# Attention, gating and recurrence branches merged, then routed experts and norm

A Trainium2 kernel in raw Bass, and a series of changes to it. Each change is traced through the code, then its result is given.

Five engine streams run side by side and are ordered only by named semaphores. The sync engine loads weight blocks into rotating raw buffers, the scalar engine copies each into `w_hi`, gpsimd or the vector engine subtracts to give `w_lo`, and the tensor engine adds three partial products into PSUM. In the pair loop the attention steps of one pair are interleaved with the projections of the next. After routing, rows are scattered into the DRAM tensor `slots`, expert tiles are computed in loops that store their results back into `slots`, and gpsimd gathers two rows per token. The vector engine forms the weighted sum with `x_rows`, normalises it, and the sync engine stores the output.

## The inputs

The reference program's inputs, by name, type and shape:

~~~text
x: float32 [1, 512, 1024]
norm1_g: float32 [1, 1024]
w_in: float32 [1, 1024, 6656]
b_gate: float32 [1, 3, 1024]
rel_bias: float32 [1, 8, 257]
sgu_norm_g: float32 [1, 512]
sgu_w: float32 [1, 4, 128, 128]
sgu_b: float32 [1, 4, 128]
conv_w: float32 [1, 4, 512]
conv_b: float32 [1, 512]
rg_wa: float32 [1, 8, 64, 64]
rg_ba: float32 [1, 512]
rg_wx: float32 [1, 8, 64, 64]
rg_bx: float32 [1, 512]
rg_lambda: float32 [1, 512]
w_branch: float32 [1, 3, 512, 1024]
w_out: float32 [1, 1024, 1024]
norm2_g: float32 [1, 1024]
router_grp_w: float32 [1, 1024, 4]
router_grp_b: float32 [1, 4]
router_exp_w: float32 [1, 1024, 16]
router_exp_b: float32 [1, 16]
exp_w_gate: float32 [1, 16, 1024, 512]
exp_w_up: float32 [1, 16, 1024, 512]
exp_w_down: float32 [1, 16, 512, 1024]
final_norm_g: float32 [1024]
~~~

## The kernel

This version passes the check below. Parts that the changes do not touch are left out, as marked.

~~~python
from collections import namedtuple
from contextlib import ExitStack
import concourse.bass as bass
from concourse import mybir
F32 = mybir.dt.float32
F32R = mybir.dt.float32r
BF16 = mybir.dt.bfloat16
I32 = mybir.dt.int32
ALU = mybir.AluOpType
ACT = mybir.ActivationFunctionType
AX = mybir.AxisListType
P = 128
TOK = 512
NT = TOK // P
D = 1024
KD = D // P
AW = 512
HEADS = 8
DH = AW // HEADS
CHUNK = 64
NPAIR = AW // P
CLIP = 128
LRU_C = 8.0
CONV = 4
NG = 4
EPG = 4
NE = NG * EPG
DE = D // 2
EPS = 1e-6
NEG = -1e30
Q0, K0, V0, U0, SV0, XG0, XR0, GL0 = (AW * i for i in range(8))
HI_SLOTS = 4
RAW_MIX = 4
AHEAD = 3
PER_PAIR = 5
PER_OUT = 9
B_SV = 0
B_V = 4
B_PAIR = 8
B_GATE = B_PAIR + PER_PAIR * NPAIR
B_OUT = B_GATE + PER_OUT * NPAIR
B_EXP = B_OUT + 8
PER_TILE = 12
PAIRED = 14
XR, KK, QQ, UU, XG = range(PER_PAIR)
BRANCH_ORDER = (2, 1, 0)
PAR_LAM, PAR_CB, PAR_BA, PAR_BX, PAR_CW, PAR_GATE = (NPAIR * n for n in (0, 1, 2, 3, 4, 8))
N_PAR = PAR_GATE + 3 * KD
OVER = 7
MAX_TILES = NE + OVER
SLOT_TILES = MAX_TILES + 1
def on_pool(r):
    return r < 4 or r % 3 == 1
LO_DVE_0 = 32
def pool_before(r):
    return sum(on_pool(x) for x in range(r))
def build(nc, a, out):
    slots = nc.dram_tensor("slots", [SLOT_TILES * P, D], F32, kind="Internal").ap()
    toep = nc.dram_tensor("toep", [HEADS, P, 3 * P], F32, kind="Internal").ap()
# ... lines 60 to 64 left out
    with ctx:
        def sem(name):
            return ctx.enter_context(nc.semaphore(name))
        def psum(name, shape, dt=F32):
            return ctx.enter_context(nc.psum_tensor(name, shape, dt))
        def sb(stack, name, shape, dt=F32):
            return stack.enter_context(nc.sbuf_tensor(name, shape, dt))
# ... lines 72 to 84 left out
        AREA_A, AREA_B = 30 * 256, 34 * 256
# ... lines 86 to 131 left out
            xT_hi = sb(s2, "xT_hi", [P, KD, P], F32R)
            xT_lo = sb(s2, "xT_lo", [P, KD, P], F32R)
            hT_hi = sb(s2, "hT_hi", [P, DE // P, P], F32R)
            hT_lo = sb(s2, "hT_lo", [P, DE // P, P], F32R)
            silu = sb(s2, "silu", [P, DE])
            hid = sb(s2, "hid", [P, DE])
            y_tile = sb(s2, "y_tile", [P, D])
            raw_c = sb(s2, "raw_c", [P, 4, 1024])
        with ExitStack() as s3:
            sb(s3, "pad_a3", [P, AREA_A])
            raw_mg = sb(s3, "raw_mg", [P, 8, 1024])
        gate_buf = raw[:, 4:6, :].rearrange("p a (b n) -> p (a b) n", n=TOK)
        def turned_x(t):
            return ps[:, 2 * t:2 * t + 2, :].rearrange("p a (b n) -> p (a b) n", n=P)
        def macc_of(k):
            return gate_buf[:, 3, :] if k % 2 == 0 else macc[:, 0, :]
        def y_lo(t):
            return raw_mg[:, t, :]
        def y_hi(t):
            return raw_mg[:, 4 + t, :] if t < 3 else raw[:, 0, :]
        ps = psum("ps", [P, 8, 512])
        S = {n: sem(n) for n in (
            "x0_sq_done x0_stat x0_rstd x0_norm x0_turned xn_hi_done xn_done "
            "hi_act lo_pool lo_dve w_used taken "
            "ident_done consts_pool consts_dve zero_done zeros_stored "
            "g1_in chan_in diag_in sgu_in relb_in toep_rev toep_out bias_in bias_done route_in g2_in "
            "sgu_raw sguT_ps sguT_done mask_done sv_sq sv_stat sv_rstd sv_done sp_exp sp_done conv_done gates_ps gates_done "
            "decay_done mult_in mult_done aux_taken c_mid b_mid ch bh c_ready b_ready mix_ps "
            "scores_ps biased exped inv_done normed probsT_ps probsT_done out_ps a_hi a_ready "
            "gate_ready wb_taken macc_done mg_hi_done mg_done x_again x2_ps x2_done x2_sq x2_stat x2_rstd xn2_done "
            "xn2T_ps xn2T_done logits_ps gexp_in gexp_done eexp_done picked counts_ps routed scattered tab "
            "x_even_in x_odd_in xT_ps xT_hi_done xT_done silu_done hid_done hT_ps hT_hi_done hT_done y_act y_dve y_even_stored y_odd_stored y_last_stored before_last_stored all_stored "
            "y_sum y_sq y_stat y_rstd y_norm y_out dve_chain").split()}
        raw_in = [sem(f"raw_in{s}") for s in range(RAW_MIX)]
        even_in = [sem(f"even_in{s}") for s in range(PER_TILE)]
        odd_in = [sem(f"odd_in{s}") for s in range(PER_TILE)]
        x0_in = [sem(f"x0_in{s}") for s in range(NT)]
        got_in = [[sem(f"got{k}_in{t}") for t in range(NT)] for k in range(2)]
        even_buf = ([raw_a[:, n, :] for n in range(3)] + [raw_c[:, n, :] for n in range(4)] + [raw[:, 4, :]]
                    + [raw_mg[:, 7, :], macc[:, :, :].rearrange("p a n -> p (a n)")] + [xn2T[:, n, :] for n in range(2)])
        odd_buf = [raw[:, n, :] for n in (5, 0, 1, 2, 3)] + [raw_mg[:, n, :] for n in range(7)]
        EVEN, ODD = (even_buf, even_in), (odd_buf, odd_in)
        def raw_buf(b):
            return raw[:, b % RAW_MIX, :] if b < B_EXP else even_buf[b - B_EXP]
        def landed(eng, b):
            if b < B_EXP:
                eng.wait_ge(raw_in[b % RAW_MIX], 16 * (b // RAW_MIX + 1))
            else:
                eng.wait_ge(even_in[b - B_EXP], 16)
        x_even, x_odd, y_even, y_odd = (xn2[:, n, :] for n in range(4))
        At = namedtuple("At", "i here here_count then then_count x x_in x_count y y_free y_count")
        def at_even(q):
            return At(2 * q, EVEN, 16 * q + 16, ODD, 16 * q + 16, x_odd, S["x_odd_in"], 16 * q + 16,
                      y_odd, S["y_odd_stored"], 16 * q)
        def at_odd(q):
            return At(2 * q + 1, ODD, 16 * q + 16, EVEN, 16 * q + 32, x_even, S["x_even_in"], 16 * q + 32,
                      y_even, S["y_even_stored"], 16 * q + 16)
        def at_last(n):
            count = 16 * (PAIRED // 2)
            return At(n + (PAIRED - 1), EVEN, n * 16 + count, EVEN, n * 16 + (count + 16),
                      x_even, S["x_even_in"], n * 16 + (count + 16), y_tile[:, :], S["y_last_stored"], n * 16)
        def loop_block(i, r):
            return i * PER_TILE + (B_EXP + 8 + r - PER_TILE)
        def place(at, r):
            (bufs, sems), count = (at.here, at.here_count) if r < PER_TILE else (at.then, at.then_count)
            return bufs[r % PER_TILE], sems[r % PER_TILE], count
        POOL_TILE = pool_before(8 + PER_TILE) - pool_before(8)
        DVE_TILE = PER_TILE - POOL_TILE
        def lo_wait(eng, b):
            if b < B_EXP:
                eng.wait_ge(S["lo_pool"], b + 1)
            elif on_pool(b - B_EXP):
                eng.wait_ge(S["lo_pool"], B_EXP + pool_before(b - B_EXP + 1))
            else:
                eng.wait_ge(S["lo_dve"], LO_DVE_0 + b - B_EXP + 1 - pool_before(b - B_EXP + 1))
        def lo_wait_loop(eng, i, r):
            tile = r // PER_TILE
            c = 8 + r % PER_TILE
            if on_pool(c):
                eng.wait_ge(S["lo_pool"], i * POOL_TILE + (B_EXP + pool_before(c + 1) + (tile - 1) * POOL_TILE))
            else:
                eng.wait_ge(S["lo_dve"],
                            i * DVE_TILE + (LO_DVE_0 + c + 1 - pool_before(c + 1) + (tile - 1) * DVE_TILE))
        def split_hi(b):
            landed(nc.scalar, b)
            if b >= HI_SLOTS:
                nc.scalar.wait_ge(S["w_used"], b - HI_SLOTS + 1)
            nc.scalar.activation(w_hi[:, b % HI_SLOTS, :], raw_buf(b), ACT.Copy)\
                .then_inc(S["hi_act"], 1)
        def split_hi_loop(at, r):
            buf, landed_in, count = place(at, r)
            nc.scalar.wait_ge(landed_in, count)
            nc.scalar.wait_ge(S["w_used"], loop_block(at.i, r) - (HI_SLOTS - 1))
            nc.scalar.activation(w_hi[:, (8 + r) % HI_SLOTS, :], buf, ACT.Copy).then_inc(S["hi_act"], 1)
        def split_lo(eng, b):
            eng.wait_ge(S["hi_act"], b + 1)
            eng.tensor_tensor(w_lo[:, b % HI_SLOTS, :], raw_buf(b),
                              w_hi[:, b % HI_SLOTS, :].bitcast(F32), ALU.subtract)\
               .then_inc(S["lo_pool"] if b < B_EXP or on_pool(b - B_EXP) else S["lo_dve"], 1)
        def split_lo_loop(eng, at, r):
            eng.wait_ge(S["hi_act"], loop_block(at.i, r) + 1)
            eng.tensor_tensor(w_lo[:, (8 + r) % HI_SLOTS, :], place(at, r)[0],
                              w_hi[:, (8 + r) % HI_SLOTS, :].bitcast(F32), ALU.subtract)\
               .then_inc(S["lo_pool"] if on_pool(8 + r) else S["lo_dve"], 1)
        def pair_block(j, r):
            return B_PAIR + PER_PAIR * j + r
        def out_block(m, r):
            return B_GATE + PER_OUT * m + r
        block = ctx.enter_context(nc.Block())
        @block.sync
        def _(sp):
            def rows2(w, k0, c0):
                return w[k0 * P:(k0 + 2) * P, c0:c0 + 512].rearrange("(k p) n -> p k n", p=P)
            def load(b, src, n_k):
                if b >= RAW_MIX:
                    lo_wait(sp, b - RAW_MIX)
                sp.dma_start(raw_buf(b).rearrange("p (k n) -> p k n", k=n_k), src).then_inc(raw_in[b % RAW_MIX], 16)
            def load_block(places, r, src):
                bufs, sems = places
                sp.dma_start(bufs[r].rearrange("p (k n) -> p k n", k=2), src).then_inc(sems[r], 16)
            def tile_source(e, before, r):
                if r < 4:
                    return rows2(w_g[e], 2 * r, 0)
                if r < 8:
                    return rows2(w_u[e], 2 * (r - 4), 0)
                return rows2(w_d[before], 2 * (r % 2), 512 * ((r - 8) // 2))
# ... lines 258 to 263 left out
            def cols(c0):
                return w_in[:, c0:c0 + P].rearrange("(k p) n -> p k n", p=P)
            sp.wait_ge(S["zero_done"], 1)
            for j in range(NPAIR):
                for r, c0 in enumerate((XR0, K0, Q0, U0, XG0)):
                    load(pair_block(j, r), cols(c0 + j * P), KD)
                for n in range(j * SLOT_TILES // NPAIR, (j + 1) * SLOT_TILES // NPAIR):
                    sp.dma_start(slots[n * P:(n + 1) * P, :], raw[:, 4, :]).then_inc(S["zeros_stored"], 16)
            for m in range(NPAIR):
                if m == 2:
# ... lines 274 to 285 left out
            for r in range(8):
                if r == 3:
                    sp.wait_ge(S["w_used"], B_OUT)
                if r == 7:
                    sp.wait_ge(S["mg_done"], KD)
# ... lines 291 to 299 left out
            sp.wait_ge(S["logits_ps"], NT)
            def load_rows(k, dst, landed_in, turned):
                if turned is not None:
                    sp.wait_ge(S["xT_ps"], turned)
                sp.dma_start(dst, slots[bass.ds(k * P, P), :]).then_inc(landed_in, 16)
            def rows_after(i, places):
                if places is EVEN:
                    load_rows(i + 1, x_odd, S["x_odd_in"], i)
                else:
                    load_rows(i + 1, x_even, S["x_even_in"], i)
# ... lines 310 to 340 left out
            for r in range(4):
                lo_wait_loop(sp, n_last + (PAIRED - 1), r - PER_TILE)
                load_block(EVEN, r, tile_source(last, last, 8 + r))
            for t in range(NT):
                sp.wait_ge(S["y_norm"], t + 1)
                sp.dma_start(out[0, t * P:(t + 1) * P, :], y_lo(t)).then_inc(S["y_out"], 16)
            sp.wait_ge(S["y_out"], 16 * NT)
        @block.gpsimd
        def _(pool):
# ... lines 350 to 361 left out
            pool.wait_ge(S["toep_rev"], 2)
            pool.dma_start(toep, probs[0:HEADS, 0, 0:3 * P].unsqueeze(1).to_broadcast([HEADS, P, 3 * P])).then_inc(S["toep_out"], 16)
            pool.wait_ge(S["toep_out"], 16)
            pool.dma_start(bias[:, :, :], bass.AP(toep.tensor, P - 1, [[3 * P - 1, P], [3 * P * P, HEADS], [1, 2 * P]]))\
# ... lines 366 to 371 left out
                    pool.memset(bias[0:CHUNK, :, 3 * CHUNK:4 * CHUNK], NEG).then_inc(S["bias_done"], 1)
                    pool.wait_ge(S["sguT_done"], 1)
                    pool.affine_select(out=sgu_wT[:, :, :], in_=sgu_wT[:, :, :], compare_op=ALU.is_ge, fill=0.0,
                                       base=0, pattern=[[0, 4], [1, P]], channel_multiplier=-1)\
                        .then_inc(S["mask_done"], 1)
            for t in range(NT):
                pool.wait_ge(S["sv_stat"], t + 1)
                pool.tensor_tensor(stat[:, 3, t:t + 1], stat[:, 2, t:t + 1], minus_half[:, :], ALU.pow)\
                    .then_inc(S["sv_rstd"], 1)
            def normalise(jp, u):
                n = 8 * jp + u
                w = P * (u % NT + 1)
                pool.wait_ge(S["inv_done"], n + 1)
                pool.tensor_scalar(probs[:, n % 2, 0:w], probs[:, n % 2, 0:w], att[:, n % 2, 2:3], None,
                                   ALU.mult).then_inc(S["normed"], 1)
            for j in range(NPAIR):
                for r in range(PER_PAIR):
                    split_lo(pool, pair_block(j, r) + AHEAD)
                    for n in range(3 * r, 3 * r + 3):
                        if j > 0 and n < 8:
                            normalise(j - 1, n)
            for m in range(NPAIR):
                n = 0
                for r in range(PER_OUT):
                    b = out_block(m, r)
                    split_lo(pool, b + AHEAD)
                    if m == 0:
                        for _ in range(2 if r % 3 == 2 else 3):
                            if n < 8:
                                normalise(NPAIR - 1, n)
                            n += 1
            for b in range(B_OUT + AHEAD, B_EXP):
                split_lo(pool, b)
            pool.memset(tri[:, :, :], 1.0).then_inc(S["consts_pool"], 1)
            pool.wait_ge(S["consts_pool"], 2)
            pool.affine_select(out=tri[:, 0, :], in_=tri[:, 0, :], compare_op=ALU.is_gt, fill=0.0, base=0,
                               pattern=[[1, P]], channel_multiplier=-1).then_inc(S["consts_pool"], 1)
            for r, (base, pattern) in enumerate((
                    (NG, [[0, NT], [-1, NG]]), (NE, [[0, NT], [-1, NE]]),
                    (0, [[P, NE]]), (0, [[1, 8]]), (0, [[1, NE]]))):
# ... lines 412 to 426 left out
            for t in range(NT):
                for k in range(2):
                    pool.indirect_dma_start(
                        slots, bass.IndirectOffsetOnAxis(ap=slot_idx[:, 2 * t + k:2 * t + k + 1], axis=0),
                        xn2[:, t, :], None).then_inc(S["scattered"], 16)
            for r in range(AHEAD, 8 + AHEAD):
                if r < 8:
# ... lines 434 to 438 left out
            def tile(at):
                for r in range(PER_TILE):
                    if on_pool(8 + r + AHEAD):
                        split_lo_loop(pool, at, r + AHEAD)
            tile(at_odd(0))
            with pool.Fori(1, PAIRED // 2) as q:
                tile(at_even(q))
                tile(at_odd(q))
            pool.wait_ge(S["tab"], 1)
            n_last = pool.value_load(tile_table[0:1, 0:1], min_val=NE - PAIRED + 1, max_val=MAX_TILES - PAIRED + 1)
            tiles = n_last + (PAIRED - 1)
            with pool.Fori(1, n_last) as n:
                tile(at_last(n))
            if on_pool(8 + AHEAD):
                split_lo_loop(pool, at_last(n_last), AHEAD)
            def gather(k, dst, t):
                pool.indirect_dma_start(
                    dst, None, slots,
                    bass.IndirectOffsetOnAxis(ap=slot_idx[:, 2 * t + k:2 * t + k + 1], axis=0))\
                    .then_inc(got_in[k][t], 16)
            pool.wait_ge(S["before_last_stored"], 1)
            for t in range(NT):
                gather(0, y_lo(t), t)
            pool.wait_ge(S["all_stored"], 1)
            for t in range(NT):
                gather(1, y_hi(t), t)
            for t in range(NT):
                pool.wait_ge(S["y_stat"], t + 1)
                pool.tensor_tensor(stat[:, 7, t:t + 1], stat[:, 6, t:t + 1], minus_half[:, :], ALU.pow)\
                    .then_inc(S["y_rstd"], 1)
        @block.scalar
        def _(act):
            act.dma_start(g1_rows[:, :], a["norm1_g"][0:1, :].broadcast_to([P, D])).then_inc(S["g1_in"], 16)
            act.dma_start(probs[0:HEADS, 1, 0:2 * CLIP + 1], a["rel_bias"][0]).then_inc(S["relb_in"], 16)
            act.dma_start(sgu_g_sb[:, :], a["sgu_norm_g"][0:1, :].broadcast_to([P, AW])).then_inc(S["sgu_in"], 16)
            act.dma_start(sgu_b_sb[:, :, :].rearrange("p g t -> p (g t)"),
# ... lines 475 to 509 left out
            for t in range(NT):
# ... lines 511 to 515 left out
                act.activation(gx[:, :], sv_rows[:, t, :], ACT.Square, accum_out=stat[:, 2, t:t + 1])\
                   .then_inc(S["sv_sq"], 1)
            act.wait_ge(S["w_used"], B_PAIR)
            for t in range(NT):
                act.activation(v_rows[:, t, :], ps[:, 4 + t, :], ACT.Copy).then_inc(S["taken"], 1)
            def exps(n):
                w = P * (n % NT + 1)
                act.wait_ge(S["biased"], n + 1)
                act.activation(probs[:, n % 2, 0:w], probs[:, n % 2, 0:w], ACT.Exp, bias=att[:, n % 2, 0:1],
                               accum_out=att[:, n % 2, 1:2]).then_inc(S["exped"], 1)
            def take_probsT(n):
                w = P * (n % NT + 1)
                act.wait_ge(S["probsT_ps"], n + 1)
                if n >= 1:
                    act.wait_ge(S["out_ps"], n)
                act.activation(probsT[:, 0:w], ps[:, 6, 0:w], ACT.Copy).then_inc(S["probsT_done"], 1)
            def attention(jp, u):
                if 3 <= u < 11:
                    take_probsT(8 * jp + u - 3)
                if u < 8:
                    exps(8 * jp + u)
            def a_out_hi(jp):
                act.wait_ge(S["out_ps"], 8 * (jp + 1))
                act.activation(br_hi[:, 0, jp, :], ps[:, 7, :], ACT.Copy).then_inc(S["a_hi"], 1)
            def take(b, dst, func):
                act.wait_ge(S["w_used"], b + 1)
                act.activation(dst, ps[:, b % 2, :], func).then_inc(S["taken"], 1)
            def c_hi(j):
                act.wait_ge(S["c_mid"], j + 1)
                act.activation(br_hi[:, 2, j, :], gx[:, :], ACT.Copy).then_inc(S["ch"], 1)
            def b_hi(j):
                act.wait_ge(S["b_mid"], j + 1)
                act.activation(br_hi[:, 1, j, :], gu[:, :], ACT.Copy).then_inc(S["bh"], 1)
# ... lines 549 to 605 left out
            def mg_hi_part(k):
                act.wait_ge(S["macc_done"], k + 1)
                act.activation(mg_hi[:, k, :], macc_of(k), ACT.Copy).then_inc(S["mg_hi_done"], 1)
# ... lines 609 to 668 left out
            def xT_hi_part(n):
                act.wait_ge(S["xT_ps"], n)
                act.activation(xT_hi[:, :, :].rearrange("p k n -> p (k n)"),
                               ps[:, 3:5, :].rearrange("p a n -> p (a n)"), ACT.Copy)\
                   .then_inc(S["xT_hi_done"], 1)
            def silu_part(used):
                act.wait_ge(S["w_used"], used)
                act.activation(silu[:, :], ps[:, 0, :], ACT.Silu).then_inc(S["silu_done"], 1)
            def hT_hi_part(n):
                act.wait_ge(S["hT_ps"], n)
                act.activation(hT_hi[:, :, :].rearrange("p k n -> p (k n)"), ps[:, 2, :], ACT.Copy)\
                   .then_inc(S["hT_hi_done"], 1)
            def y_part(used, at):
                n = at.i
                act.wait_ge(S["w_used"], used)
                act.wait_ge(at.y_free, at.y_count)
                act.activation(at.y[:, 0:512], ps[:, 5, :], ACT.Copy).then_inc(S["y_act"], 1)
                act.wait_ge(S["y_act"], n + 1)
                act.wait_ge(S["y_dve"], n + 1)
                act.dma_start(slots[bass.ds((n - 1) * P, P), :], at.y).then_inc(at.y_free, 16)
            for name in ("y_even_stored", "y_odd_stored", "y_last_stored"):
                act.sem_inc(S[name], 16)
# ... lines 691 to 702 left out
            def tile(at):
                i = at.i
                for r in range(PER_TILE):
                    split_hi_loop(at, r + AHEAD)
                    if r == 4:
                        act.wait_ge(S["hid_done"], i)
                        silu_part(loop_block(i, 4))
                    if r == 5:
                        hT_hi_part(i)
                    if r == 9:
                        xT_hi_part(i + 2)
                y_part(loop_block(i, PER_TILE), at)
            tile(at_odd(0))
            with act.Fori(1, PAIRED // 2) as q:
                tile(at_even(q))
                tile(at_odd(q))
            act.wait_ge(S["tab"], 1)
            n_last = act.value_load(tile_table[0:1, 0:1], min_val=NE - PAIRED + 1, max_val=MAX_TILES - PAIRED + 1)
            tiles = n_last + (PAIRED - 1)
            with act.Fori(1, n_last) as n:
                tile(at_last(n))
            hT_hi_part(tiles)
            split_hi_loop(at_last(n_last), AHEAD)
            act.wait_ge(S["y_even_stored"], 16 * (PAIRED // 2 + 1))
            act.wait_ge(S["y_odd_stored"], 16 * (PAIRED // 2))
            act.wait_ge(S["y_last_stored"], n_last * 16)
            act.sem_inc(S["before_last_stored"], 1)
            y_part(loop_block(tiles, 4), at_last(n_last))
            act.wait_ge(S["y_last_stored"], n_last * 16 + 16)
            act.sem_inc(S["all_stored"], 1)
            for t in range(NT):
                act.wait_ge(S["y_sum"], NT + t + 1)
                if t > 0:
                    act.wait_ge(S["y_sq"], t)
                act.activation(xn2[:, 0, :], y_lo(t), ACT.Square, accum_out=stat[:, 6, t:t + 1])\
                   .then_inc(S["y_sq"], 1)
        @block.tensor
        def _(pe):
            def three(dst, hi_l, lo_l, hi_r, lo_r, start, stop):
                pe.matmul(dst, hi_l, hi_r, start=start, stop=False)
                pe.matmul(dst, hi_l, lo_r, start=False, stop=False)
                return pe.matmul(dst, lo_l, hi_r, start=False, stop=stop)
            def w(b, part):
                return (w_hi, w_lo)[part][:, b % HI_SLOTS, :]
# ... lines 747 to 774 left out
            def cols_piece(b, bank, ks):
                for k in ks:
                    mm = three(ps[:, bank, :], w(b, 0)[:, k * P:(k + 1) * P], w(b, 1)[:, k * P:(k + 1) * P],
                               xn_hi[:, k, :], xn_lo[:, k, :], k == 0, k == KD - 1)
                if ks[-1] == KD - 1:
                    mm.then_inc(S["w_used"], 1)
            PIECES = ((0, 1, 2), (3, 4, 5), (6, 7))
            def scores(n):
# ... lines 783 to 787 left out
                if u == 0:
                    pe.wait_ge(S["taken"], pair_block(jp, QQ) + 1)
                if n >= 2:
                    pe.wait_ge(S["biased"], n - 1)
                pe.matmul(ps[:, 4 + n % 2, 0:(i + 1) * P], qT[hp, jp % 2, i * P:(i + 1) * P],
                          kT[hp, jp % 2, 0:(i + 1) * P], start=True, stop=True).then_inc(S["scores_ps"], 1)
            def turn_probs(n):
                i = n % NT
                pe.wait_ge(S["normed"], n + 1)
                if n >= 1:
                    pe.wait_ge(S["probsT_done"], n)
# ... lines 799 to 802 left out
            def times_v(n):
# ... lines 804 to 806 left out
                if u == 0 and jp > 0:
                    pe.wait_ge(S["a_ready"], jp)
                for kt in range(i + 1):
                    mm = pe.matmul(ps[DH * h:DH * (h + 1), 7, i * P:(i + 1) * P],
                                   v_rows[:, kt, (2 * jp + h) * DH:(2 * jp + h + 1) * DH],
                                   probsT[:, kt * P:(kt + 1) * P], start=(kt == 0), stop=(kt == i))
                mm.then_inc(S["out_ps"], 1)
            def attention(jp, u):
                if u < 8:
                    scores(8 * jp + u)
                if 3 <= u < 11:
                    times_v(8 * jp + u - 3)
                if 2 <= u < 10:
                    turn_probs(8 * jp + u - 2)
            for j in range(NPAIR):
                for r in range(PER_PAIR):
                    b = pair_block(j, r)
                    lo_wait(pe, b)
                    pe.wait_ge(S["taken"], b - 1 if b >= B_PAIR + 2 else 4)
                    for piece, ks in enumerate(PIECES):
                        cols_piece(b, b % 2, ks)
                        if j > 0:
                            attention(j - 1, 3 * r + piece)
                        if r == QQ and piece == 1:
                            pe.wait_ge(S["conv_done"], j + 1)
                            pe.wait_ge(S["diag_in"], 64)
                            if j > 0:
                                pe.wait_ge(S["b_mid"], j)
                            pe.matmul(ps[:, 2, :], wa_diag[:, j, :], conv[:, :], start=True, stop=True)\
                              .then_inc(S["gates_ps"], 1)
                            pe.matmul(ps[:, 3, :], wx_diag[:, j, :], conv[:, :], start=True, stop=True)\
                              .then_inc(S["gates_ps"], 1)
                        if r == XG and piece == 0:
# ... lines 840 to 884 left out
            def logits(t):
                if t == 0:
                    pe.wait_ge(S["route_in"], 80)
                pe.wait_ge(S["xn2T_done"], t + 1)
                for k in range(KD):
                    mm = pe.matmul(ps[:, 0, t * 32:t * 32 + NG + NE], xn2T[:, t % 2, k * P:(k + 1) * P],
                                   router_w[:, k, :], start=(k == 0), stop=(k == KD - 1))
                mm.then_inc(S["logits_ps"], 1)
            def turn_xn2(t):
                pe.wait_ge(S["xn2_done"], t + 1)
                if t >= 2:
                    pe.wait_ge(S["xn2T_done"], t - 1)
                for k in range(KD):
                    mm = pe.transpose(ps[:, 4 + 2 * (t % 2) + k // 4, (k % 4) * P:(k % 4 + 1) * P],
                                      xn2[:, t, k * P:(k + 1) * P], ident[:, :])
                mm.then_inc(S["xn2T_ps"], 1)
# ... lines 901 to 931 left out
            def turn_x(rows, landed_in, count):
                pe.wait_ge(landed_in, count)
                for k in range(KD):
                    mm = pe.transpose(ps[:, 3 + k // 4, (k % 4) * P:(k % 4 + 1) * P],
                                      rows[:, k * P:(k + 1) * P], ident[:, :])
                mm.then_inc(S["xT_ps"], 1)
            def turn_h(n):
                pe.wait_ge(S["hid_done"], n)
                for k in range(DE // P):
                    mm = pe.transpose(ps[:, 2, k * P:(k + 1) * P], hid[:, k * P:(k + 1) * P], ident[:, :])
                mm.then_inc(S["hT_ps"], 1)
            def expert_block(slot, bank, k0, n_k, hi, lo):
                for kk in range(2):
                    k = k0 + kk
                    mm = three(ps[:, bank, :], hi[:, k, :], lo[:, k, :],
                               w_hi[:, slot, kk * 512:(kk + 1) * 512], w_lo[:, slot, kk * 512:(kk + 1) * 512],
                               k == 0, k == n_k - 1)
                mm.then_inc(S["w_used"], 1)
# ... lines 950 to 955 left out
            def tile(at):
                i = at.i
                for r in range(PER_TILE):
                    if r == 0:
                        pe.wait_ge(S["xT_done"], i + 1)
                        pe.wait_ge(S["silu_done"], i)
                    if r == 4:
                        turn_h(i)
                    if r == 8:
                        turn_x(at.x, at.x_in, at.x_count)
                        pe.wait_ge(S["hT_done"], i)
                    lo_wait_loop(pe, i, r)
                    slot = (8 + r) % HI_SLOTS
                    if r < 8:
                        expert_block(slot, r // 4, 2 * (r % 4), KD, xT_hi, xT_lo)
                    else:
                        expert_block(slot, 5 + (r - 8) // 2, 2 * (r % 2), DE // P, hT_hi, hT_lo)
# ... lines 973 to 981 left out
            turn_h(tiles)
            pe.wait_ge(S["hT_done"], tiles)
            pe.wait_ge(S["y_act"], tiles)
            pe.wait_ge(S["y_dve"], tiles)
            for r in range(4):
                lo_wait_loop(pe, tiles, r)
                expert_block((8 + r) % HI_SLOTS, 5 + r // 2, 2 * (r % 2), DE // P, hT_hi, hT_lo)
        @block.vector
        def _(dve):
            chained = [0]
            def link(ins):
                chained[0] += 1
                ins.then_inc(S["dve_chain"], 1)
                dve.wait_ge(S["dve_chain"], chained[0])
            dve.sem_inc(S["lo_dve"], LO_DVE_0)
            dve.sem_inc(S["y_dve"], 1)
# ... lines 998 to 1039 left out
            link(dve.scalar_tensor_tensor(out=acc, in0=acc, scalar=2.0, in1=mag, op0=ALU.mult, op1=ALU.add))
            dve.tensor_scalar(chan[:, 2, :], acc, LRU_C, None, ALU.mult).then_inc(S["sp_done"], 1)
            link(dve.tensor_scalar(chan[:, 3, :], acc, -LRU_C, None, ALU.mult))
            link(dve.memset(xrT[:, 0:CONV - 1], 0.0))
# ... lines 1044 to 1053 left out
            def bias_and_max(n):
                h, i = n // NT, n % NT
                w, buf = P * (i + 1), n % 2
                dve.wait_ge(S["scores_ps"], n + 1)
                if n == 0:
                    dve.wait_ge(S["bias_done"], 1)
                if n >= 2:
                    dve.wait_ge(S["probsT_ps"], n - 1)
                near = min(2, i + 1) * P
                if w > near:
                    link(dve.tensor_scalar(probs[:, buf, 0:w - near], ps[:, 4 + buf, 0:w - near], DH ** -0.5,
                                           bias[:, h, 0:1], ALU.mult, ALU.add))
                link(dve.scalar_tensor_tensor(out=probs[:, buf, w - near:w], in0=ps[:, 4 + buf, w - near:w],
                                              scalar=DH ** -0.5, in1=bias[:, h, 2 * P - near:],
                                              op0=ALU.mult, op1=ALU.add))
                dve.tensor_reduce(att[:, buf, 0:1], probs[:, buf, 0:w], AX.X, ALU.max, negate=True)\
                   .then_inc(S["biased"], 1)
            def inverse(n):
                dve.wait_ge(S["exped"], n + 1)
                dve.reciprocal(att[:, n % 2, 2:3], att[:, n % 2, 1:2]).then_inc(S["inv_done"], 1)
            def attention(jp, u):
                if u < 8:
                    bias_and_max(8 * jp + u)
                    inverse(8 * jp + u)
            def a_out_lo(jp):
                dve.wait_ge(S["a_hi"], jp + 1)
                dve.tensor_tensor(br_lo[:, 0, jp, :], ps[:, 7, :], br_hi[:, 0, jp, :].bitcast(F32),
                                  ALU.subtract).then_inc(S["a_ready"], 1)
            def convolve(j):
                dve.wait_ge(S["taken"], pair_block(j, XR) + 1)
                if j > 0:
                    dve.wait_ge(S["c_mid"], j)
                link(dve.tensor_scalar(conv[:, :], xrT[:, 0:TOK], par[:, PAR_CW + j:PAR_CW + j + 1], None, ALU.mult))
# ... lines 1087 to 1092 left out
            def recurrence_in(j):
# ... lines 1094 to 1097 left out
                link(dve.scalar_tensor_tensor(out=rgate[:, :], in0=conv[:, :], scalar=1.0, in1=rgate[:, :],
                                              op0=ALU.add, op1=ALU.mult))
                dve.tensor_scalar(rgate[:, :], rgate[:, :], 0.0, None, ALU.max).then_inc(S["mult_in"], 1)
            def recurrence(j):
                dve.wait_ge(S["mult_done"], j + 1)
                link(dve.tensor_tensor(igate[:, :], igate[:, :], rgate[:, :], ALU.mult))
                link(dve.tensor_tensor_scan(out=conv[:, :], data0=decay[:, :], data1=igate[:, :], initial=0.0,
                                            op0=ALU.mult, op1=ALU.add))
            def c_out(j):
                dve.wait_ge(S["taken"], pair_block(j, XG) + 1)
                dve.tensor_tensor(gx[:, :], gx[:, :], conv[:, :], ALU.mult).then_inc(S["c_mid"], 1)
            def b_out(j):
                dve.wait_ge(S["mix_ps"], j + 1)
                dve.wait_ge(S["taken"], pair_block(j, UU) + 1)
                link(dve.tensor_tensor(rgate[:, :].rearrange("p (n t) -> p n t", n=NT),
                                       ps[:, 2, :].rearrange("p (n t) -> p n t", n=NT),
                                       sgu_b_sb[:, j, :].unsqueeze(1).to_broadcast([P, NT, P]), ALU.add))
                dve.tensor_tensor(gu[:, :], gu[:, :], rgate[:, :], ALU.mult).then_inc(S["b_mid"], 1)
            def lo_parts(j):
                dve.wait_ge(S["ch"], j + 1)
                dve.tensor_tensor(br_lo[:, 2, j, :], gx[:, :], br_hi[:, 2, j, :].bitcast(F32), ALU.subtract)\
                   .then_inc(S["c_ready"], 1)
                dve.wait_ge(S["bh"], j + 1)
                dve.tensor_tensor(br_lo[:, 1, j, :], gu[:, :], br_hi[:, 1, j, :].bitcast(F32), ALU.subtract)\
                   .then_inc(S["b_ready"], 1)
# ... lines 1123 to 1139 left out
            def gated(m, o, c):
                g = 6 * m + 2 * o + c
                k = 2 * m + c
                dve.wait_ge(S["w_used"], out_block(m, 3 * o + 2) + 1)
                dve.wait_ge(S["gate_ready"], g + 1)
                if o == 0:
# ... lines 1146 to 1159 left out
            def mg_lo_part(k):
                dve.wait_ge(S["mg_hi_done"], k + 1)
                dve.tensor_tensor(mg_lo[:, k, :], macc_of(k), mg_hi[:, k, :].bitcast(F32), ALU.subtract)\
                   .then_inc(S["mg_done"], 1)
# ... lines 1164 to 1215 left out
            def spread(x, *shape):
                return x.unsqueeze(2).to_broadcast([P, *shape])
            def first_of(dst, x, best, weight, scratch, top, n):
                link(dve.tensor_tensor(scratch, x, spread(best, NT, n), ALU.is_equal))
                link(dve.tensor_tensor(scratch, scratch, weight, ALU.mult))
                link(dve.tensor_reduce(top, scratch, AX.X, ALU.max))
                link(dve.tensor_tensor(dst, scratch, spread(top, NT, n), ALU.is_equal))
            def four(n):
                return route[:, 2, NT * n:NT * (n + 1)]
# ... lines 1225 to 1305 left out
            def xT_lo_part(n):
                dve.wait_ge(S["xT_hi_done"], n)
                dve.tensor_tensor(xT_lo[:, :, :].rearrange("p k n -> p (k n)"),
                                  ps[:, 3:5, :].rearrange("p a n -> p (a n)"),
                                  xT_hi[:, :, :].rearrange("p k n -> p (k n)").bitcast(F32), ALU.subtract)\
                   .then_inc(S["xT_done"], 1)
            def hT_lo_part(n):
                dve.wait_ge(S["hT_hi_done"], n)
                dve.tensor_tensor(hT_lo[:, :, :].rearrange("p k n -> p (k n)"), ps[:, 2, :],
                                  hT_hi[:, :, :].rearrange("p k n -> p (k n)").bitcast(F32), ALU.subtract)\
                   .then_inc(S["hT_done"], 1)
            def hidden(used, n):
                dve.wait_ge(S["w_used"], used)
                dve.wait_ge(S["silu_done"], n)
                dve.tensor_tensor(hid[:, :], silu[:, :], ps[:, 1, :], ALU.mult).then_inc(S["hid_done"], 1)
            xT_lo_part(1)
            for r in range(AHEAD, 8):
# ... lines 1323 to 1329 left out
            def tile(at):
                i = at.i
                for r in range(PER_TILE):
                    if not on_pool(8 + r + AHEAD):
                        split_lo_loop(dve, at, r + AHEAD)
                    if r == 5:
                        hT_lo_part(i)
                    if r == 8:
                        dve.wait_ge(S["hT_ps"], i)
                        hidden(loop_block(i, 8), i + 1)
                    if r == 9:
                        xT_lo_part(i + 2)
                dve.wait_ge(S["w_used"], loop_block(i, PER_TILE))
                dve.wait_ge(at.y_free, at.y_count)
                dve.tensor_copy(at.y[:, 512:1024], ps[:, 6, :]).then_inc(S["y_dve"], 1)
            tile(at_odd(0))
            with dve.Fori(1, PAIRED // 2) as q:
# ... lines 1347 to 1351 left out
            with dve.Fori(1, n_last) as n:
                tile(at_last(n))
            hT_lo_part(tiles)
            if not on_pool(8 + AHEAD):
                split_lo_loop(dve, at_last(n_last), AHEAD)
            dve.wait_ge(S["w_used"], loop_block(tiles, 4))
            dve.wait_ge(S["y_last_stored"], n_last * 16)
            dve.tensor_copy(y_tile[:, 512:1024], ps[:, 6, :]).then_inc(S["y_dve"], 1)
            for t in range(NT):
                dve.wait_ge(got_in[0][t], 16)
                dve.scalar_tensor_tensor(out=y_lo(t), in0=y_lo(t), scalar=w_first[:, 0, t:t + 1],
                                         in1=x_rows[:, t, :], op0=ALU.mult, op1=ALU.add)\
                   .then_inc(S["y_sum"], 1)
            def last_norm(t):
                dve.wait_ge(S["y_sq"], t + 1)
                dve.tensor_scalar(stat[:, 6, t:t + 1], stat[:, 6, t:t + 1], 1.0 / D, EPS, ALU.mult, ALU.add)\
                   .then_inc(S["y_stat"], 1)
                dve.wait_ge(S["y_rstd"], t + 1)
                dve.scalar_tensor_tensor(out=y_lo(t), in0=y_lo(t), scalar=stat[:, 7, t:t + 1],
                                         in1=gf_rows[:, :], op0=ALU.mult, op1=ALU.mult)\
                   .then_inc(S["y_norm"], 1)
            for t in range(NT):
                dve.wait_ge(got_in[1][t], 16)
                dve.wait_ge(S["y_sum"], t + 1)
                dve.scalar_tensor_tensor(out=y_lo(t), in0=y_hi(t), scalar=w_first[:, 1, t:t + 1],
                                         in1=y_lo(t), op0=ALU.mult, op1=ALU.add).then_inc(S["y_sum"], 1)
                if t > 0:
                    last_norm(t - 1)
            last_norm(NT - 1)
_INS = ("x", "norm1_g", "w_in", "b_gate", "rel_bias", "sgu_norm_g", "sgu_w", "sgu_b", "conv_w", "conv_b",
        "rg_wa", "rg_ba", "rg_wx", "rg_bx", "rg_lambda", "w_branch", "w_out", "norm2_g", "router_grp_w",
        "router_grp_b", "router_exp_w", "router_exp_b", "exp_w_gate", "exp_w_up", "exp_w_down", "final_norm_g")
def kernel(**inputs):
    import numpy as np
    import concourse.bacc as bacc
    from concourse.bass_utils import run_bass_kernel_spmd
    nc = bacc.Bacc("TRN2", target_bir_lowering=False, num_devices=1)
    arrays, args = {}, {}
    for name in _INS:
        x = np.ascontiguousarray(inputs[name])
        arrays[f"in_{name}"] = x
        args[name] = nc.dram_tensor(f"in_{name}", x.shape, mybir.dt.from_np(x.dtype), kind="ExternalInput").ap()
    out = nc.dram_tensor("out", (1, TOK, D), F32, kind="ExternalOutput").ap()
# ... lines 1395 to 1398 left out
~~~

## The check

Each version is built for the chip and then run in the instruction-level simulator with its race detector on. The run must end, and the outputs must be finite and agree with the reference within bounds. A version can fail by a data race (a PSUM bank conflict among them), a semaphore race, a deadlock, NaN or inf, wrong values, a read of memory that it has not written, or a refusal by the build. The simulator fills memory that was never written with NaN and refuses most reads of bytes that still belong to an earlier tile.

## Change 1, to the kernel above

~~~diff
--- before.py
+++ after.py
@@ -161,12 +161,12 @@
             "gate_ready wb_taken macc_done mg_hi_done mg_done x_again x2_ps x2_done x2_sq x2_stat x2_rstd xn2_done "
             "xn2T_ps xn2T_done logits_ps gexp_in gexp_done eexp_done picked counts_ps routed scattered tab "
             "x_even_in x_odd_in xT_ps xT_hi_done xT_done silu_done hid_done hT_ps hT_hi_done hT_done y_act y_dve y_even_stored y_odd_stored y_last_stored before_last_stored all_stored "
-            "y_sum y_sq y_stat y_rstd y_norm y_out dve_chain").split()}
+            "y_got_in y_sum y_sq y_stat y_rstd y_norm y_out dve_chain").split()}
         raw_in = [sem(f"raw_in{s}") for s in range(RAW_MIX)]
         even_in = [sem(f"even_in{s}") for s in range(PER_TILE)]
         odd_in = [sem(f"odd_in{s}") for s in range(PER_TILE)]
         x0_in = [sem(f"x0_in{s}") for s in range(NT)]
-        got_in = [[sem(f"got{k}_in{t}") for t in range(NT)] for k in range(2)]
+        got_in = [sem(f"got_in{s}") for s in range(NT)]
         even_buf = ([raw_a[:, n, :] for n in range(3)] + [raw_c[:, n, :] for n in range(4)] + [raw[:, 4, :]]
                     + [raw_mg[:, 7, :], macc[:, :, :].rearrange("p a n -> p (a n)")] + [xn2T[:, n, :] for n in range(2)])
         odd_buf = [raw[:, n, :] for n in (5, 0, 1, 2, 3)] + [raw_mg[:, n, :] for n in range(7)]
@@ -455,7 +455,7 @@
                 pool.indirect_dma_start(
                     dst, None, slots,
                     bass.IndirectOffsetOnAxis(ap=slot_idx[:, 2 * t + k:2 * t + k + 1], axis=0))\
-                    .then_inc(got_in[k][t], 16)
+                    .then_inc(got_in[t], 16)
             pool.wait_ge(S["before_last_stored"], 1)
             for t in range(NT):
                 gather(0, y_lo(t), t)
@@ -1358,7 +1358,7 @@
             dve.wait_ge(S["y_last_stored"], n_last * 16)
             dve.tensor_copy(y_tile[:, 512:1024], ps[:, 6, :]).then_inc(S["y_dve"], 1)
             for t in range(NT):
-                dve.wait_ge(got_in[0][t], 16)
+                dve.wait_ge(got_in[t], 16)
                 dve.scalar_tensor_tensor(out=y_lo(t), in0=y_lo(t), scalar=w_first[:, 0, t:t + 1],
                                          in1=x_rows[:, t, :], op0=ALU.mult, op1=ALU.add)\
                    .then_inc(S["y_sum"], 1)
@@ -1371,7 +1371,7 @@
                                          in1=gf_rows[:, :], op0=ALU.mult, op1=ALU.mult)\
                    .then_inc(S["y_norm"], 1)
             for t in range(NT):
-                dve.wait_ge(got_in[1][t], 16)
+                dve.wait_ge(got_in[t], 32)
                 dve.wait_ge(S["y_sum"], t + 1)
                 dve.scalar_tensor_tensor(out=y_lo(t), in0=y_hi(t), scalar=w_first[:, 1, t:t + 1],
                                          in1=y_lo(t), op0=ALU.mult, op1=ALU.add).then_inc(S["y_sum"], 1)
~~~

The change replaces the eight `got_in[k][t]` semaphores with four `got_in[t]`, waited on at 16 and then at 32, and adds the name `y_got_in` to the semaphore list. Two things are to be checked: whether `got_in[t]` at 32 means that `y_hi(t)` has landed, and whether `got_in[t]` can reach 16 only when the whole gather into `y_lo(t)` has landed.

Both gathers of a row block `t` carry `.then_inc(got_in[t], 16)`: 16 for `y_lo(t)` and 16 for `y_hi(t)`. The later wait, `dve.wait_ge(got_in[t], 32)`, asks for the whole sum, so it passes only when both gathers have landed. That place holds, and the added name `y_got_in` only allocates a semaphore.

The earlier wait is `dve.wait_ge(got_in[t], 16)`. Pool issues `gather(0, y_lo(t), t)`, holds at `pool.wait_ge(S["all_stored"], 1)`, then issues `gather(1, y_hi(t), t)`, with no wait on `got_in` between. `all_stored` follows the last store, which needs `y_dve` from the vector engine's copy into `y_tile`; that copy stands in front of the wait for 16. So nothing orders the second gather after that wait.

The Trainium skill's DMA page has 16 engines each post +1, and lets two DMAs in flight fill one count. Fifteen posts of the first gather and one of the second make 16 while part of `y_lo(t)` is missing. This is a semaphore race.

Verdict: it fails with a semaphore race.

Result: the version failed with a semaphore race.

~~~text
SemaphoreRace: Pool (I-1128) increments semaphore 242:got_in0 from 16 to 32 and is not ordered after DVE (I-6366)'s wait for it >= 16, which can be met by Pool (I-1115) (incremented it to 16) and also by this update: on hardware the wait may pass after either.
~~~

## Change 2, to the kernel above

~~~diff
--- before.py
+++ after.py
@@ -160,13 +160,13 @@
             "scores_ps biased exped inv_done normed probsT_ps probsT_done out_ps a_hi a_ready "
             "gate_ready wb_taken macc_done mg_hi_done mg_done x_again x2_ps x2_done x2_sq x2_stat x2_rstd xn2_done "
             "xn2T_ps xn2T_done logits_ps gexp_in gexp_done eexp_done picked counts_ps routed scattered tab "
-            "x_even_in x_odd_in xT_ps xT_hi_done xT_done silu_done hid_done hT_ps hT_hi_done hT_done y_act y_dve y_even_stored y_odd_stored y_last_stored before_last_stored all_stored "
-            "y_sum y_sq y_stat y_rstd y_norm y_out dve_chain").split()}
+            "x_even_in x_odd_in xT_ps xT_hi_done xT_done silu_done hid_done hT_ps hT_hi_done hT_done y_act y_dve y_even_stored y_odd_stored y_last_stored all_stored "
+            "y_got_in y_sum y_sq y_stat y_rstd y_norm y_out dve_chain").split()}
         raw_in = [sem(f"raw_in{s}") for s in range(RAW_MIX)]
         even_in = [sem(f"even_in{s}") for s in range(PER_TILE)]
         odd_in = [sem(f"odd_in{s}") for s in range(PER_TILE)]
         x0_in = [sem(f"x0_in{s}") for s in range(NT)]
-        got_in = [[sem(f"got{k}_in{t}") for t in range(NT)] for k in range(2)]
+        got_in = [sem(f"got_in{s}") for s in range(NT)]
         even_buf = ([raw_a[:, n, :] for n in range(3)] + [raw_c[:, n, :] for n in range(4)] + [raw[:, 4, :]]
                     + [raw_mg[:, 7, :], macc[:, :, :].rearrange("p a n -> p (a n)")] + [xn2T[:, n, :] for n in range(2)])
         odd_buf = [raw[:, n, :] for n in (5, 0, 1, 2, 3)] + [raw_mg[:, n, :] for n in range(7)]
@@ -451,17 +451,13 @@
                 tile(at_last(n))
             if on_pool(8 + AHEAD):
                 split_lo_loop(pool, at_last(n_last), AHEAD)
-            def gather(k, dst, t):
-                pool.indirect_dma_start(
-                    dst, None, slots,
-                    bass.IndirectOffsetOnAxis(ap=slot_idx[:, 2 * t + k:2 * t + k + 1], axis=0))\
-                    .then_inc(got_in[k][t], 16)
-            pool.wait_ge(S["before_last_stored"], 1)
-            for t in range(NT):
-                gather(0, y_lo(t), t)
             pool.wait_ge(S["all_stored"], 1)
             for t in range(NT):
-                gather(1, y_hi(t), t)
+                for k, dst in enumerate((y_lo(t), y_hi(t))):
+                    pool.indirect_dma_start(
+                        dst, None, slots,
+                        bass.IndirectOffsetOnAxis(ap=slot_idx[:, 2 * t + k:2 * t + k + 1], axis=0))\
+                        .then_inc(got_in[t], 16)
             for t in range(NT):
                 pool.wait_ge(S["y_stat"], t + 1)
                 pool.tensor_tensor(stat[:, 7, t:t + 1], stat[:, 6, t:t + 1], minus_half[:, :], ALU.pow)\
@@ -723,15 +719,13 @@
                 tile(at_last(n))
             hT_hi_part(tiles)
             split_hi_loop(at_last(n_last), AHEAD)
+            y_part(loop_block(tiles, 4), at_last(n_last))
             act.wait_ge(S["y_even_stored"], 16 * (PAIRED // 2 + 1))
             act.wait_ge(S["y_odd_stored"], 16 * (PAIRED // 2))
-            act.wait_ge(S["y_last_stored"], n_last * 16)
-            act.sem_inc(S["before_last_stored"], 1)
-            y_part(loop_block(tiles, 4), at_last(n_last))
             act.wait_ge(S["y_last_stored"], n_last * 16 + 16)
             act.sem_inc(S["all_stored"], 1)
             for t in range(NT):
-                act.wait_ge(S["y_sum"], NT + t + 1)
+                act.wait_ge(S["y_sum"], 2 * t + 2)
                 if t > 0:
                     act.wait_ge(S["y_sq"], t)
                 act.activation(xn2[:, 0, :], y_lo(t), ACT.Square, accum_out=stat[:, 6, t:t + 1])\
@@ -1358,11 +1352,14 @@
             dve.wait_ge(S["y_last_stored"], n_last * 16)
             dve.tensor_copy(y_tile[:, 512:1024], ps[:, 6, :]).then_inc(S["y_dve"], 1)
             for t in range(NT):
-                dve.wait_ge(got_in[0][t], 16)
+                dve.wait_ge(got_in[t], 32)
                 dve.scalar_tensor_tensor(out=y_lo(t), in0=y_lo(t), scalar=w_first[:, 0, t:t + 1],
                                          in1=x_rows[:, t, :], op0=ALU.mult, op1=ALU.add)\
                    .then_inc(S["y_sum"], 1)
-            def last_norm(t):
+                dve.wait_ge(S["y_sum"], 2 * t + 1)
+                dve.scalar_tensor_tensor(out=y_lo(t), in0=y_hi(t), scalar=w_first[:, 1, t:t + 1],
+                                         in1=y_lo(t), op0=ALU.mult, op1=ALU.add).then_inc(S["y_sum"], 1)
+            for t in range(NT):
                 dve.wait_ge(S["y_sq"], t + 1)
                 dve.tensor_scalar(stat[:, 6, t:t + 1], stat[:, 6, t:t + 1], 1.0 / D, EPS, ALU.mult, ALU.add)\
                    .then_inc(S["y_stat"], 1)
@@ -1370,14 +1367,6 @@
                 dve.scalar_tensor_tensor(out=y_lo(t), in0=y_lo(t), scalar=stat[:, 7, t:t + 1],
                                          in1=gf_rows[:, :], op0=ALU.mult, op1=ALU.mult)\
                    .then_inc(S["y_norm"], 1)
-            for t in range(NT):
-                dve.wait_ge(got_in[1][t], 16)
-                dve.wait_ge(S["y_sum"], t + 1)
-                dve.scalar_tensor_tensor(out=y_lo(t), in0=y_hi(t), scalar=w_first[:, 1, t:t + 1],
-                                         in1=y_lo(t), op0=ALU.mult, op1=ALU.add).then_inc(S["y_sum"], 1)
-                if t > 0:
-                    last_norm(t - 1)
-            last_norm(NT - 1)
 _INS = ("x", "norm1_g", "w_in", "b_gate", "rel_bias", "sgu_norm_g", "sgu_w", "sgu_b", "conv_w", "conv_b",
         "rg_wa", "rg_ba", "rg_wx", "rg_bx", "rg_lambda", "w_branch", "w_out", "norm2_g", "router_grp_w",
         "router_grp_b", "router_exp_w", "router_exp_b", "exp_w_gate", "exp_w_up", "exp_w_down", "final_norm_g")
~~~

The change drops `before_last_stored`, issues both gathers of each `t` after `all_stored` on one `got_in[t]`, and does the two sums of each `t` back to back. Two things are to be checked: whether `all_stored` is raised only after every store into `slots` has landed, and whether the `y_sum` counts awaited by the vector and scalar engines match the new order of the sums.

The three store semaphores each start at 16 through `act.sem_inc(S[name], 16)`, and each `y_part` adds 16. `tile(at_odd(0))` and six trips of `at_odd(q)` make seven even stores, so 128, the awaited `16 * (PAIRED // 2 + 1)`. Six trips of `at_even(q)` give 112, the awaited `16 * (PAIRED // 2)`. The last loop runs `n_last - 1` times and the moved `y_part` adds one more, giving `n_last * 16 + 16`. Each wait is the full count, so every one of these stores has landed before `act.sem_inc(S["all_stored"], 1)`. `got_in[t]` is awaited only at 32, the full count of its two gathers.

For each `t` the vector engine's sums take `y_sum` from `2 * t` to `2 * t + 2`. The second sum waits for `2 * t + 1`, which needs every increment issued until then. The scalar engine waits for `2 * t + 2`, at most 8 of 8 increments, and the Trainium skill's PSUM page calls the vector queue strict FIFO. No sum waits for `y_sq`; the in-place scaling waits for `y_sq` at `t + 1`.

Verdict: it passes the check.

Result: the version passed the check.

## Change 3, on top of change 2

~~~diff
--- before.py
+++ after.py
@@ -138,17 +138,25 @@
             y_tile = sb(s2, "y_tile", [P, D])
             raw_c = sb(s2, "raw_c", [P, 4, 1024])
         with ExitStack() as s3:
-            sb(s3, "pad_a3", [P, AREA_A])
-            raw_mg = sb(s3, "raw_mg", [P, 8, 1024])
+            sb(s3, "pad_a3", [P, AREA_A + AREA_B])
+            sb(s3, "pad_x3", [P, NT * D])
+            sb(s3, "pad_g3", [P, 2 * D])
+            y_got = sb(s3, "y_got", [P, 4, D])
+        with ExitStack() as s5:
+            sb(s5, "pad_a5", [P, AREA_A])
+            raw_mg = sb(s5, "raw_mg", [P, 8, 1024])
+        with ExitStack() as s4:
+            sb(s4, "pad_a4", [P, NT * D])
+            y_more = sb(s4, "y_more", [P, 4, D])
         gate_buf = raw[:, 4:6, :].rearrange("p a (b n) -> p (a b) n", n=TOK)
         def turned_x(t):
             return ps[:, 2 * t:2 * t + 2, :].rearrange("p a (b n) -> p (a b) n", n=P)
         def macc_of(k):
             return gate_buf[:, 3, :] if k % 2 == 0 else macc[:, 0, :]
         def y_lo(t):
-            return raw_mg[:, t, :]
+            return y_got[:, t, :]
         def y_hi(t):
-            return raw_mg[:, 4 + t, :] if t < 3 else raw[:, 0, :]
+            return y_more[:, t, :]
         ps = psum("ps", [P, 8, 512])
         S = {n: sem(n) for n in (
             "x0_sq_done x0_stat x0_rstd x0_norm x0_turned xn_hi_done xn_done "
@@ -1062,13 +1070,16 @@
                                               op0=ALU.mult, op1=ALU.add))
                 dve.tensor_reduce(att[:, buf, 0:1], probs[:, buf, 0:w], AX.X, ALU.max, negate=True)\
                    .then_inc(S["biased"], 1)
-            def inverse(n):
+            def normalise(n):
+                w = P * (n % NT + 1)
                 dve.wait_ge(S["exped"], n + 1)
-                dve.reciprocal(att[:, n % 2, 2:3], att[:, n % 2, 1:2]).then_inc(S["inv_done"], 1)
+                link(dve.reciprocal(att[:, n % 2, 2:3], att[:, n % 2, 1:2]))
+                dve.tensor_scalar(probs[:, n % 2, 0:w], probs[:, n % 2, 0:w], att[:, n % 2, 2:3], None,
+                                  ALU.mult).then_inc(S["normed"], 1)
             def attention(jp, u):
                 if u < 8:
                     bias_and_max(8 * jp + u)
-                    inverse(8 * jp + u)
+                    normalise(8 * jp + u)
             def a_out_lo(jp):
                 dve.wait_ge(S["a_hi"], jp + 1)
                 dve.tensor_tensor(br_lo[:, 0, jp, :], ps[:, 7, :], br_hi[:, 0, jp, :].bitcast(F32),
~~~

The change places the gathered rows in new overlays `y_got` and `y_more`, and replaces the vector engine's `inverse` with a `normalise` that also scales `probs` and raises `normed`. Two things are to be checked: whether the bytes under `y_got` and `y_more` are out of use when the gathers write them, and whether every wait on `inv_done` has an instruction that raises it.

`y_got` starts 7680 + 8704 + 4096 + 2048 = 22528 words into its stack, and `y_more` covers words 4096 to 8192 of its own. The gathers that fill them stand behind `pool.wait_ge(S["all_stored"], 1)`, far behind Pool's attention loop. Those gathers are issued only if that loop ends.

Pool keeps its own `normalise`, which opens with `pool.wait_ge(S["inv_done"], n + 1)`. The diff removes the vector engine's `.then_inc(S["inv_done"], 1)`; its new function links the reciprocal and raises `normed`. In pair 1, with `r` at 0, Pool runs `split_lo` on block 16, bringing `lo_pool` to 17, and then waits for `inv_done` at 1 while it stays at 0.

Block 17 is never split. The tensor engine's `lo_wait(pe, b)` for block 17 needs `lo_pool` at 18, as does the sync engine before loading block 21. The scalar engine's `split_hi(21)` needs that load. None of them can raise `inv_done`: deadlock. A second fault, Pool scaling the same `probs` again, lies behind this wait and is not reached.

Verdict: it deadlocks.

Result: the version deadlocked.

~~~text
DeadlockException: Deadlock detected!
simulate(): machine quiescent with 17 timeline(s) still parked — deadlock:
  core 0 I-108: parked on SemWait { wait: SyncWait { sync_type: semaphore, id: 108, ant_name: Some("lo_pool"), wait_mode: sem_ge_imm, wait_value: Some(18), wait_reg: None }, receive_overhead_ns: 0 }
  core 0 I-1353: parked on SemWait { wait: SyncWait { sync_type: semaphore, id: 210, ant_name: Some("raw_in1"), wait_mode: sem_ge_imm, wait_value: Some(96), wait_reg: None }, receive_overhead_ns: 4 }
  core 0 I-2836: parked on SemWait { wait: SyncWait { sync_type: semaphore, id: 108, ant_name: Some("lo_pool"), wait_mode: sem_ge_imm, wait_value: Some(18), wait_reg: None }, receive_overhead_ns: 12 }
[cut]
~~~
